# A change to a kernel

A Trainium2 kernel in raw Bass. Each change is traced through the code before it is run; then its result is given, and at the end why.

## The inputs

From the reference program:

~~~python
D_MODEL = 1024
BATCH = 1
SEQ = 256
DEPTH = 2
N_MIXERS = 2
CONV_WIDTH = 31
SSM_GROUP = 16
SSM_GROUPS = D_MODEL // SSM_GROUP
SSM_STATE = 64
DT_MIN = 1e-3
DT_MAX = 1e-1
D_FF_DENSE = 2816
N_EXPERTS = 8
TOP_K = 2
D_FF_EXPERT = 3584
NORM_EPS = 1e-6
N_CONV_LAYERS = (DEPTH + 1) // 2
N_SSM_LAYERS = DEPTH // 2
kernel_name = "hybrid_conformer_s5_moe_adaln"
F32 = jnp.float32
~~~

The reference program's inputs, by name, type and shape:

~~~text
x: float32 [1, 256, 1024]
c: float32 [1, 1024]
mod_w: float32 [2, 1024, 6144]
mod_b: float32 [2, 6144]
norm1_g: float32 [2, 1024]
norm2_g: float32 [2, 1024]
conv_w_pw1: float32 [1, 1024, 2048]
conv_b_pw1: float32 [1, 2048]
conv_w_dw: float32 [1, 31, 1024]
conv_b_dw: float32 [1, 1024]
conv_ln_g: float32 [1, 1024]
conv_ln_b: float32 [1, 1024]
conv_w_pw2: float32 [1, 1024, 1024]
conv_b_pw2: float32 [1, 1024]
ssm_a_re: float32 [1, 64, 64]
ssm_a_im: float32 [1, 64, 64]
ssm_log_dt: float32 [1, 64]
ssm_b_re: float32 [1, 64, 64, 16]
ssm_b_im: float32 [1, 64, 64, 16]
ssm_c_re: float32 [1, 64, 16, 64]
ssm_c_im: float32 [1, 64, 16, 64]
ssm_d: float32 [1, 1024]
ssm_w_glu: float32 [1, 1024, 2048]
ssm_b_glu: float32 [1, 2048]
ffn_w_gate: float32 [1, 1024, 2816]
ffn_w_up: float32 [1, 1024, 2816]
ffn_w_down: float32 [1, 2816, 1024]
moe_w_router: float32 [1, 1024, 8]
moe_b_router: float32 [1, 8]
moe_w_gate: float32 [1, 8, 1024, 3584]
moe_w_up: float32 [1, 8, 1024, 3584]
moe_w_down: float32 [1, 8, 3584, 1024]
final_norm_g: float32 [1024]
~~~

## The kernel

This version passes the check below. Parts that the changes do not touch are left out, as marked.

~~~python
from contextlib import ExitStack
import numpy as np
import concourse.bass as bass
from concourse import mybir
F32 = mybir.dt.float32
F32R = mybir.dt.float32r
I32 = mybir.dt.int32
ACT = mybir.ActivationFunctionType
ALU = mybir.AluOpType
AX = mybir.AxisListType
P = 128
D, T, DEPTH = 1024, 256, 2
KC = D // P
TB = T // P
TAPS = 31
GROUPS, GC, NS = 64, 16, 64
TILES = GROUPS * NS // P
FD, FE, NE = 2816, 3584, 8
# ... lines 19 to 57 stand in the diff
def expert_halves():
    out = []
# ... lines 60 to 64 left out
HALVES = expert_halves()
# ... lines 66 to 70 left out
HW = 2048
# ... lines 72 to 77 left out
MAX_ITEMS = NE + 3
# ... lines 79 to 83 left out
ROWS = {}
# ... lines 85 to 93 left out
        ROWS[_n] = (_tile, _r, _k)
        _r += _k
ROW_TILES = [96, 128, TAPS * KC - 128, 112, 96]
def trunk(nc, x, c, mod_w, mod_b, norm1_g, norm2_g, w_pw1, b_pw1, w_dw, b_dw, ln_g, ln_b, w_pw2,
# ... lines 98 to 100 left out
    with ctx:
        BASE = 16512
        def at(name, shape, offset, dtype=F32):
            return nc.alloc_sbuf_tensor_at(name, shape, dtype, offset=BASE + offset)
        def sem(name):
            return ctx.enter_context(nc.semaphore(name))
        KB = 1024
        ring = at("ring", [P, RAW_SLOTS * HW], 0)
        LOW = 80 * KB
        bbT = [at(f"bbT_{n}", [P, KC, P], LOW + 4 * KB * n) for n, _ in enumerate("ri")]
        cT = [at(f"cT_{n}", [P, KC, P], LOW + 8 * KB + 4 * KB * n) for n, _ in enumerate("ri")]
        modacc = at("modacc", [P, 2, 512], LOW + 16 * KB)
# ... lines 113 to 116 left out
        B = 112 * KB
        x_tok = at("x_tok", [P, TB, D], B)
        PAD = T + TAPS - 1
        upad = at("upad", [P, KC, PAD], B + 8 * KB)
        conv = at("conv", [P, KC, T], B + 17 * KB + 512)
        rows = at("rows", [P, len(ROW_TILES), P], B + 26 * KB)
# ... lines 123 to 138 left out
        hT = at("hT", [P, KC, T], 176 * KB)
        yT = at("yT", [P, KC, T], 184 * KB)
        xe_hi = at("xe_hi", [P, KC, P], 176 * KB, F32R)
        xe_lo = at("xe_lo", [P, KC, P], 180 * KB, F32R)
        hh = at("hh", [P, 2, 4, P], 184 * KB, F32R)
        hl = at("hl", [P, 2, 4, P], 188 * KB, F32R)
        M = 192 * KB
        ident = at("ident", [P, P], M)
        ones = at("ones", [P, P], M + 512)
# ... lines 148 to 159 stand in the diff
        tmp = at("tmp", [P, 2, 512], M + 11072)
        silu_g = at("silu_g", [P, 512], M + 11072)
        hid_e = at("hid_e", [P, 512], M + 13120)
        rt = at("rt", [P, 12, TB, NE], M + 4256)
        tri = at("tri", [P, P], M + 6976)
        iota_s = at("iota_s", [P, P], M + 6976 + 512)
        wr = at("wr", [P, KC, NE], B)
        R = M + 15168
        logit = at("logit", [P, TB, NE], R)
        items = at("items", [P, MAX_ITEMS + 1, 4], R + 64)
# ... lines 170 to 174 left out
        ldt_rows = at("ldt_rows", [P, 4], R + 416)
        psum = [ctx.enter_context(nc.psum_tensor(f"bank{n}", [P, 512], F32)) for n in range(8)]
        def col(name, i=0):
            tile, r, _ = ROWS[name]
            return cols[:, tile, r + i:r + i + 1]
        def colv(name, i, n):
            tile, r, _ = ROWS[name]
            return cols[:, tile, r + i:r + i + n]
        def dw(tap, kc):
            r = tap * KC + kc
            return cols[:, 1 + r // P, r % P:r % P + 1]
        def early(n, parts):
            s = slot_of(n)
            return ring[:, s * 4096:(s + 1) * 4096].rearrange("p (k n) -> p k n", k=parts)
        x_in, rows_in, s5_in, wr_in, fg_in, out_done = (
            sem(n) for n in ("x_in", "rows_in", "s5_in", "wr_in", "fg_in", "out_done"))
        arr = [sem(f"arr{n}") for n in range(EARLY_SLOTS)]
# ... lines 192 to 201 stand in the diff
        pair_done, sig_ready, pair_used = sem("pair_done"), sem("sig_ready"), sem("pair_used")
        conv_ready, mean_sum, cent_ready = sem("conv_ready"), sem("mean_sum"), sem("cent_ready")
# ... lines 204 to 210 stand in the diff
        act_own, pool_own = sem("act_own"), sem("pool_own")
        ones_pad = sem("ones_pad")
        bu_done, bu_used, scan_ready, prod_d, prod_p, prod_used, ys_pre, z_ready = (
            sem(n) for n in ("bu_done", "bu_used", "scan_ready", "prod_d", "prod_p", "prod_used",
                             "ys_pre", "z_ready"))
        log_done, rank_done, mask_ready, diag_ready, g2_done = (
            sem(n) for n in ("log_done", "rank_done", "mask_ready", "diag_ready", "g2_done"))
        tok_t, tok_c, exp2_in, exp2 = sem("tok_t"), sem("tok_c"), sem("exp2_in"), sem("exp2")
        items_ready, g2row_ready = sem("items_ready"), sem("g2row_ready")
        raw_in = [sem(f"raw_in{n}") for n in range(RAW_SLOTS)]
        hi_ready, lo_ready, hi_used, lo_used = (sem(n) for n in ("hi_ready", "lo_ready", "hi_used", "lo_used"))
        s_ready, he_ready, t_done, hh_ready, hl_ready = (
            sem(n) for n in ("s_ready", "he_ready", "t_done", "hh_ready", "hl_ready"))
        yx_ready, comb_done, comb_used = (sem(n) for n in ("yx_ready", "comb_done", "comb_used"))
        sel_ready, selg_ready, selg_t, selgT_ready = (sem(n) for n in ("sel_ready", "selg_ready", "selg_t", "selgT_ready"))
        gath_done, xh_ready, xl_ready = sem("gath_done"), sem("xh_ready"), sem("xl_ready")
        fin_var, fin_std, fin_ready = (sem(n) for n in ("fin_var", "fin_std", "fin_ready"))
        selgT_zero, now_ready, acc_half = sem("selgT_zero"), sem("now_ready"), sem("acc_half")
        block = ctx.enter_context(nc.Block())
# ... lines 230 to 254 stand in the diff
                    w = w_pw1 if kind == "pw1" else w_glu
                    for g in range(2):
                        src = w[0, :, g * D + i * 256:g * D + (i + 1) * 256]
                        sp.dma_start(early(n, KC)[:, :, g * 256:(g + 1) * 256],
                                     src.rearrange("(k p) n -> p k n", p=P)).then_inc(a, 16)
                elif kind == "gu":
# ... lines 261 to 264 left out
                elif kind == "pw2":
                    src = w_pw2[0, :, i * 512:(i + 1) * 512]
                    sp.dma_start(early(n, KC), src.rearrange("(k p) n -> p k n", p=P)).then_inc(a, 16)
                else:
                    src = w_down[0, i * 256:(i + 1) * 256, :]
                    sp.dma_start(early(n, 4)[:, 0:2, :], src.rearrange("(k p) n -> p k n", p=P)).then_inc(a, 16)
            def half(e, n):
                kind, j, h = HALVES[n]
                s = n % RAW_SLOTS
                e1 = bass.ds(e, 1)
                if kind == "D":
                    src = e_down[0, e1, j * 512 + h * 256:j * 512 + (h + 1) * 256, :]
                    src = src.rearrange("e (k p) n -> p (e k) n", p=P)
                    dst = ring[:, s * HW:(s + 1) * HW].rearrange("p (k n) -> p k n", k=2)
                else:
# ... lines 280 to 282 left out
                    dst = ring[:, s * HW:(s + 1) * HW].rearrange("p (k n) -> p k n", k=4)
# ... lines 284 to 315 left out
        def _(pool):
# ... lines 317 to 357 left out
            pool.wait_ge(pool_own, own + 1)
            pool.affine_select(out=tri[:, :], in_=tri[:, :], compare_op=ALU.is_ge, fill=0.0,
# ... lines 360 to 389 stand in the diff
                act.dma_start(craw[n][:, :, :], w[0].rearrange("g c s -> (g c) s").rearrange("(k p) s -> p k s", p=P)).then_inc(s5_in, 16)
            for n, k in enumerate(ROW_TILES):
                act.wait_ge(rows_t, 4 if n < 4 else 5)
# ... lines 393 to 402 stand in the diff
                    act.wait_ge(ready, first(kc))
                    act.activation(dst[:, kc, :], src[:, kc, :], ACT.Square).then_inc(sq_ready, 1)
            def root(k):
                act.wait_ge(var_ready, k + 1)
                act.activation(nrm[:, 1, :], nrm[:, 0, :], ACT.Sqrt).then_inc(std_ready, 1)
            def shifted(k, func, shift, src):
# ... lines 409 to 419 stand in the diff
                for n in range(KC):
                    act.wait_ge(pair_done, k0 + n + 1)
                    if k0 + n >= 2:
                        act.wait_ge(pair_used, k0 + n - 1)
                    act.activation(tmp[:, n % 2, 0:T], psum[4 + n % 2][:, T:2 * T], ACT.Sigmoid,
                                   bias=bias(n)).then_inc(sig_ready, 1)
            def s5_copies(ns):
                for n in ns:
                    act.wait_ge(blk_t, n + 1)
                    src = psum[n % 2][:, :].rearrange("p (k s) -> p k s", k=4)
                    dst = (bbT[n // 2] if n < 4 else cT[n // 2 - 2])[:, (n % 2) * 4:(n % 2) * 4 + 4, :]
# ... lines 431 to 439 stand in the diff
                if n >= 2:
                    act.wait_ge(h2_ready, n - 1)
                act.activation(tmp[:, n % 2, 0:T], psum[4 + n % 2][:, 0:T], ACT.Identity,
                               scale=mc(0, G1, n), bias=ab[:, 2, n:n + 1]).then_inc(pw2_tmp, 1)
            squares(hT, sq, h2_ready, lambda kc: kc + 1)
# ... lines 445 to 455 left out
            for b in range(FBLOCKS):
                for f in (2 * b, 2 * b + 1):
                    act.wait_ge(gu_done, f + 1)
# ... lines 459 to 473 stand in the diff
            squares(hT, sq_late, h4_ready, lambda kc: kc + 1)
            root(4)
            shifted(4, ACT.Identity, lambda kc: mc(1, SH2, kc), yT)
            act.wait_ge(exp2_in, 1)
            act.activation(rt[:, 4, :, 1], rt[:, 4, :, 0], ACT.Exp).then_inc(exp2, 1)
            for n in range(8):
                act.wait_ge(tok_t, n + 1)
                src = psum[n % 4][:, :]
                dst = (acc if n < 4 else y_tok)[:, (n // 2) % 2, (n % 2) * 512:(n % 2) * 512 + 512]
                act.activation(dst, src, ACT.Copy).then_inc(tok_c, 1)
            for n in range(2):
                act.wait_ge(g2_done, n + 1)
                act.activation(g2_row[:, n * 512:(n + 1) * 512], psum[4 + n][:, :], ACT.Copy).then_inc(g2row_ready, 1)
            for g in range(2):
                act.wait_ge(gath_done, g + 1)
                act.activation(xe_hi[:, 4 * g:4 * g + 4, :], psum[7][:, :].rearrange("p (k s) -> p k s", k=4),
                               ACT.Copy).then_inc(xh_ready, 1)
            act.wait_ge(items_ready, 1)
            total = act.value_load(count_i[0:1, 0:1], min_val=NE, max_val=MAX_ITEMS)
            with act.Fori(0, total) as i:
                for n in range(NH):
# ... lines 495 to 512 left out
                    if g is not None:
                        act.wait_ge(gath_done, i * 2 + g + 3)
                        act.activation(xe_hi[:, 4 * g:4 * g + 4, :],
                                       psum[7][:, :].rearrange("p (k s) -> p k s", k=4),
                                       ACT.Copy).then_inc(xh_ready, 1)
# ... lines 518 to 528 left out
        def _(v):
            links = [0]
            def link(ins):
                links[0] += 1
                ins.then_inc(chain, 1)
                v.wait_ge(chain, links[0])
            v.wait_ge(rows_in, 16 * len(ROWS))
            for g in range(2):
# ... lines 537 to 542 stand in the diff
                link(v.tensor_reduce(masks[:, g:g + 1], idv[:, g], axis=AX.XY, op=ALU.add))
            for g in range(2):
# ... lines 545 to 576 left out
            def variance(k, waited, sums):
                v.wait_ge(sum_ready, k + 1)
                v.tensor_scalar(nrm[:, 0, :], psum[7][:, 0:T], 1.0 / D, EPS, ALU.mult, ALU.add).then_inc(var_ready, 1)
# ... lines 580 to 584 left out
                link(v.scalar_tensor_tensor(nrm[:, 1, :], nrm[:, 1, :], 1.5, nrm[:, 2, :], ALU.add, ALU.mult))
            def scaled(dst, src, gain):
# ... lines 587 to 596 stand in the diff
                v.scalar_tensor_tensor(ab[:, o, :], mc(l, m), 1.0, colv(name, l * KC, KC),
                                       ALU.add, ALU.mult).then_inc(ab_ready, 1)
# ... lines 599 to 627 left out
            for n in range(2):
# ... lines 629 to 639 stand in the diff
                v.wait_ge(sig_ready, n + 1)
# ... lines 641 to 655 stand in the diff
            link(v.tensor_scalar(nrm[:, 2, :], psum[7][:, 0:T], 1.0 / D, None, ALU.mult))
            for kc in range(KC):
                v.tensor_tensor(conv[:, kc, :], conv[:, kc, :], nrm[:, 2, :], ALU.subtract).then_inc(cent_ready, 1)
            variance(1, None, None)
            rsqrt(1)
            scaled(conv, conv, lambda kc: col("ln_g", kc))
            for n in range(KC):
                v.wait_ge(pw2_tmp, n + 1)
                v.tensor_tensor(hT[:, n, :], hT[:, n, :], tmp[:, n % 2, 0:T], ALU.add).then_inc(h2_ready, 1)
            v.wait_ge(ab_ready, 3)
# ... lines 666 to 692 stand in the diff
                    if f >= 4:
# ... lines 694 to 704 stand in the diff
                    link(v.scalar_tensor_tensor(tabc[:, made, :], iota_t[:, :], sp5[:, 13, i:i + 1],
                                                tabs[:, made, :], ALU.mult, ALU.subtract))
                    link(v.scalar_tensor_tensor(tabc[:, made, :], iota_t[:, :], sp5[:, 14, i:i + 1],
# ... lines 708 to 723 stand in the diff
            v.wait_ge(tab_ready, TILES)
            ta, tb_ = tmp[:, 0, :], tmp[:, 1, :]
            for b in range(NB):
# ... lines 727 to 757 left out
                if b % 4 == 1 and b > 1:
                    mm = b // 4 - 1
                    v.wait_ge(prod_used, 4 * mm + 4)
                    for k in range(2):
                        kc = 2 * mm + k
                        v.scalar_tensor_tensor(yT[:, kc, :], yT[:, kc, :], col("ssm_d", kc),
                                               psum[4 + mm % 2][:, k * T:(k + 1) * T], ALU.mult, ALU.add).then_inc(ys_pre, 1)
            v.wait_ge(prod_used, NB)
            for k in range(2):
# ... lines 767 to 772 stand in the diff
                                       tmp[:, n % 2, 0:T], ALU.add, ALU.mult).then_inc(pair_used, 1)
                v.wait_ge(pair_used, KC + n + 1)
                v.scalar_tensor_tensor(hT[:, n, :], tmp[:, n % 2, T:2 * T], mc(1, G1, n), hT[:, n, :],
# ... lines 776 to 783 left out
            v.wait_ge(log_done, TB)
# ... lines 785 to 914 left out
        def _(pe):
            mm = nc.tensor.matmul
            pe.wait_ge(consts, 2)
            pe.wait_ge(rows_ready, 1)
            for n, k in enumerate(ROW_TILES):
                nc.tensor.transpose(psum[0 if n < 4 else 1][:, (n % 4) * P:(n % 4) * P + k], rows[0:k, n, :],
                                    ident[0:k, 0:k]).then_inc(rows_t, 1)
            pe.wait_ge(x_in, 32)
            for n in range(4):
                if n >= 2:
                    pe.wait_ge(h_ready, n - 1)
# ... lines 926 to 932 stand in the diff
                for kc in range(KC):
                    pe.wait_ge(ready, base + kc + 1)
                    ins = mm(psum[7][:, 0:T], ones[:, :], src[:, kc, :], start=kc == 0, stop=kc == KC - 1)
                ins.then_inc(done, 1)
            def pairs(kind, k0, ready):
                for n in range(KC):
                    t = WHERE[(kind, n // 2)]
                    if n % 2 == 0:
                        pe.wait_ge(arr[slot_of(t)], arrived_count(t))
# ... lines 942 to 944 left out
                    for kc in range(KC):
                        if n == 0:
                            pe.wait_ge(ready, kc + 1 if k0 == 0 else KC)
                        mm(psum[4 + n % 2][:, 0:T], w[:, kc, (n % 2) * P:(n % 2) * P + P], yT[:, kc, :],
                           start=kc == 0, stop=kc == KC - 1)
                    for kc in range(KC):
                        o = 256 + (n % 2) * P
# ... lines 952 to 987 stand in the diff
                    pe.wait_ge(blk_c, n - 1)
                src = bblk[n // 2] if n < 4 else cblk[n // 2 - 2]
                for k in range(4):
                    kc = (n % 2) * 4 + k
                    a = src[:, 4 * kc:4 * kc + 4, :].rearrange("p i c -> p (i c)") if n < 4 else src[:, kc, :]
                    ins = nc.tensor.transpose(psum[n % 2][:, k * P:(k + 1) * P], a, ident[:, :])
                ins.then_inc(blk_t, 1)
            sums(0, conv_ready, conv, mean_sum)
            pe.wait_ge(cent_ready, 1)
            sums(KC, sq_ready, sq, sum_ready)
            for n in range(KC):
                t = WHERE[("pw2", n // 4)]
                if n % 4 == 0:
                    pe.wait_ge(arr[slot_of(t)], arrived_count(t))
# ... lines 1002 to 1004 left out
                for kc in range(KC):
                    if n == 0:
                        pe.wait_ge(y_ready, KC + kc + 1)
# ... lines 1008 to 1011 left out
            def down(b):
                t = WHERE[("down", b)]
                pe.wait_ge(arr[slot_of(t)], arrived_count(t))
                w = early(t, 4)
# ... lines 1016 to 1022 stand in the diff
                                 hid[:, f % 4, :], start=f == 0 and n % 2 == 0, stop=f == 2 * FBLOCKS - 1,
                                 skip_group_check=True)
                    ins.then_inc(down_used, 1)
            for b in range(FBLOCKS):
                t = WHERE[("gu", b)]
                pe.wait_ge(arr[slot_of(t)], arrived_count(t))
                w = early(t, KC)
                for k in range(2):
# ... lines 1031 to 1033 left out
                    for g in range(2):
                        for kc in range(KC):
                            if f == 0 and g == 0:
                                pe.wait_ge(y_ready, 2 * KC + kc + 1)
                            o = g * 256 + k * P
# ... lines 1039 to 1050 stand in the diff
                if b >= 2:
                    pe.wait_ge(bu_used, b - 1)
                for k in range(2):
                    kc = 2 * m + k
                    pe.wait_ge(y_ready, 3 * KC + kc + 1)
# ... lines 1056 to 1060 left out
            def c_products(b):
                m, qq = b // 4, b % 4
                if qq == 0 and m >= 2:
                    pe.wait_ge(ys_pre, 2 * (m - 1))
                pe.wait_ge(prod_d, 2 * b + 2)
                pe.wait_ge(prod_p, 2 * b + 2)
                for k in range(2):
                    kc = 2 * m + k
                    for t in range(4):
                        ins = mm(psum[4 + m % 2][32 * qq:32 * qq + 32, k * T:(k + 1) * T],
                                 cT[t // 2][:, kc, 32 * qq:32 * qq + 32], prod[:, t, k, :],
                                 start=t == 0, stop=t == 3)
                ins.then_inc(prod_used, 1)
            b_products(0)
# ... lines 1075 to 1082 stand in the diff
                for kc in range(KC):
                    pe.wait_ge(y_ready, 4 * KC + kc + 1)
                    mm(psum[6][:, 64 * tb:64 * tb + NE], yT[:, kc, tb * P:(tb + 1) * P], wr[:, kc, :],
                       start=kc == 0, stop=False)
                mm(psum[6][:, 64 * tb:64 * tb + NE], ones[0:1, :], brow[0:1, :], start=False, stop=True).then_inc(log_done, 1)
# ... lines 1088 to 1101 left out
            mm(psum[6][:, 256:256 + NE], ones[:, :], rt[:, 2, 1, :], start=False, stop=True).then_inc(rank_done, 1)
# ... lines 1103 to 1128 left out
            def product(i, n):
                kind, j, h = HALVES[n]
# ... lines 1131 to 1140 left out
                else:
                    if n == 0:
                        pe.wait_ge(xl_ready, i * 2 + 2)
                    bank = psum[(0 if kind == "G" else 2) + j % 2]
# ... lines 1145 to 1199 left out
def kernel(**inputs):
# ... lines 1201 to 1206 left out
    for name in _INS:
        a = _np.ascontiguousarray(inputs[name])
        arrays[f"in_{name}_dram"] = a
        args.append(nc.dram_tensor(f"in_{name}_dram", a.shape, _mybir.dt.from_np(a.dtype),
                                   kind="ExternalInput").ap())
# ... lines 1212 to 1215 left out
~~~

## The check

Each version is built for the chip and then run in the instruction-level simulator with its race detector on. The run must end, and the outputs must be finite and agree with the reference within bounds. A version can fail by a data race, a semaphore race, a deadlock, NaN or inf, wrong values, a read of memory that it has not written, or a refusal by the build. The simulator fills memory that was never written with NaN and refuses most reads of bytes that still belong to an earlier tile.

## Change 1, to the kernel above

~~~diff
--- before.py
+++ after.py
@@ -19,39 +19,41 @@
 FBLOCKS = FD // 256
 EPS = 1e-6
 EARLY_SLOTS = 5
-MODS_AT = [0, 2, 1, 2, 1, 2, 1, 2, 1, 1, 1]
 SH1, SC1, G1, SH2, SC2, G2 = range(6)
+MOD_ORDER = [(0, SC1), (0, SH1), (0, G1), (0, SC2), (0, SH2), (0, G2),
+             (1, SC1), (1, SH1), (1, G1), (1, SC2), (1, SH2), (1, G2)]
+CONV_MODS, FFN_MODS, S5_MODS = 2, 6, 8
+FFN_MOD_BLOCKS = (2, 4, 6, 8)
 def early_stream():
-    tiles = [("mod", (0, v, h), "pe") for v in (SC1, SH1) for h in range(2)]
-    tiles += [("pw1", q, "pe") for q in range(4)]
-    tiles += [("mod", (0, v, h), "pe") for v in (G1, SC2, SH2) for h in range(2)]
-    tiles += [("pw2", q, "pe") for q in range(2)]
-    late = [("mod", (l, v, h), "dve") for l, v in
-            ((0, G2), (1, SC1), (1, SH1), (1, G1), (1, SC2), (1, SH2), (1, G2)) for h in range(2)]
+    mods = [("mod", 2 * k + h) for k in range(len(MOD_ORDER)) for h in range(2)]
+    tiles = mods[:2 * CONV_MODS]
+    tiles += [("pw1", q) for q in range(4)]
+    tiles += mods[2 * CONV_MODS:2 * FFN_MODS]
+    tiles += [("pw2", q) for q in range(2)]
+    late = mods[2 * FFN_MODS:2 * S5_MODS]
     for b in range(FBLOCKS):
-        tiles.append(("gu", b, "pe"))
+        tiles.append(("gu", b))
+        if b in FFN_MOD_BLOCKS:
+            tiles.append(late.pop(0))
         if b:
-            tiles.append(("down", b - 1, "pe"))
-        tiles += [late.pop(0) for _ in range(MODS_AT[b])]
-    tiles.append(("down", FBLOCKS - 1, "pe"))
-    tiles += [("glu", q, "pe") for q in range(4)]
+            tiles.append(("down", b - 1))
+    tiles.append(("down", FBLOCKS - 1))
+    tiles += mods[2 * S5_MODS:]
+    tiles += [("glu", q) for q in range(4)]
     assert not late
     return tiles
 STREAM = early_stream()
 SHIFT = -len(STREAM) % EARLY_SLOTS
-WHERE = {(k, i): n for n, (k, i, _) in enumerate(STREAM)}
+WHERE = {(k, i): n for n, (k, i) in enumerate(STREAM)}
 DMAS_OF = {"mod": 1, "pw1": 2, "pw2": 1, "gu": 2, "down": 1, "glu": 2}
 def slot_of(n):
     return (n + SHIFT) % EARLY_SLOTS
 def arrived_count(n):
     return 16 * sum(DMAS_OF[STREAM[m][0]] for m in range(n + 1) if slot_of(m) == slot_of(n))
-LATE_MODS = [i for k, i, who in STREAM if who == "dve"]
-EARLY_MODS = [i for k, i, who in STREAM if k == "mod" and who == "pe"]
 def consumed(n):
-    kind, i, who = STREAM[n]
-    if kind == "mod":
-        return ("modacc_ready", LATE_MODS.index(i) + 1) if who == "dve" else ("modp", EARLY_MODS.index(i) + 1)
-    return {"pw1": ("pair_done", 2 * i + 2), "glu": ("pair_done", KC + 2 * i + 2),
+    kind, i = STREAM[n]
+    return {"mod": ("mod_part", i + 1),
+            "pw1": ("pair_done", 2 * i + 2), "glu": ("pair_done", KC + 2 * i + 2),
             "pw2": ("pw2_done", 4 * i + 4), "gu": ("gu_done", 2 * i + 2),
             "down": ("down_used", 2 * i + 2)}[kind]
 FT = FE // 512
@@ -148,12 +150,16 @@
         cols = at("cols", [P, len(ROW_TILES), P], M + 1024)
         modc = at("modc", [P, DEPTH * 6, KC], M + 3584)
         ab = at("ab", [P, 8, KC], M + 3968)
-        cond = at("cond", [P, KC], M + 4224)
+        cond = at("cond", [P, KC, 32], B + 61 * KB)
+        cond_late = at("cond_late", [P, KC, 32], M + 1024 + 512)
+        sum_col = at("sum_col", [P, 1], M + 4224)
+        modraw = at("modraw", [P, DEPTH * 6, KC], M + 15616)
         sp5 = at("sp5", [P, 20, TILES], M + 4256)
         sp5i = at("sp5i", [P, TILES], M + 6816, I32)
         masks = at("masks", [P, 4], M + 6944)
         iota_t = at("iota_t", [P, T], M + 6976)
         nrm = at("nrm", [P, 3, T], M + 8000)
+        modacc_s5 = at("modacc_s5", [P, 512], M + 8000)
         sel = at("sel", [P, TB, P], M + 8000)
         selg = at("selg", [P, TB, P], M + 9024)
         selgT = at("selgT", [P, T], M + 10048)
@@ -192,10 +198,10 @@
         consts = sem("consts")
         rows_ready = sem("rows_ready")
         rows_t, cols_ready = sem("rows_t"), sem("cols_ready")
-        cond_ready = sem("cond_ready")
+        cond_ready, sum_col_ready = sem("cond_ready"), sem("sum_col_ready")
         x_t, h_ready = sem("x_t"), sem("h_ready")
-        modp, modc_ready = sem("modp"), sem("modc_ready")
-        modacc_ready = sem("modacc_ready")
+        mod_part, mod_acc, mod_sum, mod_raw, modc_ready = (
+            sem(n) for n in ("mod_part", "mod_acc", "mod_sum", "mod_raw", "modc_ready"))
         ab_ready = sem("ab_ready")
         sq_ready, sum_ready, var_ready, std_ready = (sem(n) for n in ("sq_ready", "sum_ready", "var_ready", "std_ready"))
         raw_ready, y_ready = sem("raw_ready"), sem("y_ready")
@@ -204,7 +210,7 @@
         pw2_done, pw2_tmp, h2_ready = sem("pw2_done"), sem("pw2_tmp"), sem("h2_ready")
         gu_done, gsil, hid_ready, down_used = (sem(n) for n in ("gu_done", "gsil", "hid_ready", "down_used"))
         h3_ready, h4_ready = sem("h3_ready"), sem("h4_ready")
-        chain = sem("chain")
+        chain, tap = sem("chain"), sem("tap")
         blk_ready, blk_t, blk_c = sem("blk_ready"), sem("blk_t"), sem("blk_c")
         trig_in, trig, trig_out = sem("trig_in"), sem("trig"), sem("trig_out")
         rnd_ready, frac_ready, sin_ready, tab_ready = (sem(n) for n in ("rnd_ready", "frac_ready", "sin_ready", "tab_ready"))
@@ -230,25 +236,53 @@
         S5_TABLE_ORDER = [(2 * m + k) * 4 + q for m in range(4) for q in range(4) for k in range(2)]
         TABLES_AT = [0, 4, 4] + [3] * 8
         NB = 16
-        MOD_ORDER = [(0, SC1), (0, SH1), (0, G1), (0, SC2), (0, SH2),
-                     (0, G2), (1, SC1), (1, SH1), (1, G1), (1, SC2), (1, SH2), (1, G2)]
-        PE_MODS = 5
-        MOD_BANK = [6, 3, 6, 2, 3, 7, 6, 7, 6, 7, 6, 7]
+        def mod_place(m):
+            if m < 2 * FFN_MODS:
+                return psum[3 + 3 * (m % 2)], psum[2], modacc[:, m % 2, :].rearrange("p (a n) -> p a n", a=2)
+            if m < 2 * S5_MODS:
+                return psum[6], psum[7], tmp[:, :, T:2 * T]
+            return psum[6], psum[7], modacc_s5[:, :].rearrange("p (a n) -> p a n", a=2)
         def mc(l, v, kc=None):
             a = modc[:, l * 6 + v, :]
             return a if kc is None else a[:, kc:kc + 1]
-        CONSUMED = {"modacc_ready": modacc_ready, "modp": modp, "pair_done": pair_done,
+        CONSUMED = {"mod_part": mod_part, "pair_done": pair_done,
                     "pw2_done": pw2_done, "gu_done": gu_done, "down_used": down_used}
+        dwr = w_dw[0].rearrange("t (k p) -> (t k) p", p=P)
+        row_srcs = {
+            "mod_b": mod_b.rearrange("l (k p) -> (l k) p", p=P),
+            "dw_lo": dwr[0:P, :], "dw_hi": dwr[P:TAPS * KC, :],
+            "c": c.rearrange("a (k p) -> (a k) p", p=P),
+            "norm1_g": norm1_g.rearrange("l (k p) -> (l k) p", p=P),
+            "norm2_g": norm2_g.rearrange("l (k p) -> (l k) p", p=P),
+            "b_pw1": b_pw1.rearrange("a (k p) -> (a k) p", p=P),
+            "b_dw": b_dw.rearrange("a (k p) -> (a k) p", p=P),
+            "ln_g": ln_g.rearrange("a (k p) -> (a k) p", p=P),
+            "ln_b": ln_b.rearrange("a (k p) -> (a k) p", p=P),
+            "b_pw2": b_pw2.rearrange("a (k p) -> (a k) p", p=P),
+            "ssm_d": ssm_d.rearrange("a (k p) -> (a k) p", p=P),
+            "b_glu": b_glu.rearrange("a (k p) -> (a k) p", p=P),
+            "a_re": a_re[0].rearrange("(i g) s -> i (g s)", g=2),
+            "a_im": a_im[0].rearrange("(i g) s -> i (g s)", g=2),
+            "log_dt": log_dt[0].rearrange("(i g) -> i g", g=2),
+        }
+        ROW_NAMES = sorted(ROWS, key=lambda name: name != "c")
+        def load_rows(eng, names):
+            for name in names:
+                tile, r, k = ROWS[name]
+                dst = ldt_rows[r:r + k, 0:2] if name == "log_dt" else rows[r:r + k, tile, :]
+                eng.dma_start(dst, row_srcs[name]).then_inc(rows_in, 16)
         @block.sync
         def _(sp):
-            for n, (kind, i, who) in enumerate(STREAM):
+            sp.dma_start(x_tok[:, 0, :], x[0, 0:P, :]).then_inc(x_in, 16)
+            load_rows(sp, ROW_NAMES[1::2])
+            for n, (kind, i) in enumerate(STREAM):
                 prev = n - EARLY_SLOTS
                 if prev >= 0:
                     name, count = consumed(prev)
                     sp.wait_ge(CONSUMED[name], count)
                 a = arr[slot_of(n)]
                 if kind == "mod":
-                    l, v, h = i
+                    (l, v), h = MOD_ORDER[i // 2], i % 2
                     src = mod_w[l, :, v * D + h * 512:v * D + (h + 1) * 512]
                     sp.dma_start(early(n, KC), src.rearrange("(k p) n -> p k n", p=P)).then_inc(a, 16)
                 elif kind in ("pw1", "glu"):
@@ -360,30 +394,8 @@
                                base=0, pattern=[[1, P]], channel_multiplier=-1).then_inc(consts, 1)
         @block.scalar
         def _(act):
-            for tb in range(TB):
-                act.dma_start(x_tok[:, tb, :], x[0, tb * P:(tb + 1) * P, :]).then_inc(x_in, 16)
-            dwr = w_dw[0].rearrange("t (k p) -> (t k) p", p=P)
-            srcs = {
-                "mod_b": mod_b.rearrange("l (k p) -> (l k) p", p=P),
-                "dw_lo": dwr[0:P, :], "dw_hi": dwr[P:TAPS * KC, :],
-                "c": c.rearrange("a (k p) -> (a k) p", p=P),
-                "norm1_g": norm1_g.rearrange("l (k p) -> (l k) p", p=P),
-                "norm2_g": norm2_g.rearrange("l (k p) -> (l k) p", p=P),
-                "b_pw1": b_pw1.rearrange("a (k p) -> (a k) p", p=P),
-                "b_dw": b_dw.rearrange("a (k p) -> (a k) p", p=P),
-                "ln_g": ln_g.rearrange("a (k p) -> (a k) p", p=P),
-                "ln_b": ln_b.rearrange("a (k p) -> (a k) p", p=P),
-                "b_pw2": b_pw2.rearrange("a (k p) -> (a k) p", p=P),
-                "ssm_d": ssm_d.rearrange("a (k p) -> (a k) p", p=P),
-                "b_glu": b_glu.rearrange("a (k p) -> (a k) p", p=P),
-                "a_re": a_re[0].rearrange("(i g) s -> i (g s)", g=2),
-                "a_im": a_im[0].rearrange("(i g) s -> i (g s)", g=2),
-                "log_dt": log_dt[0].rearrange("(i g) -> i g", g=2),
-            }
-            for name, (tile, r, k) in ROWS.items():
-                w = 2 if name == "log_dt" else P
-                act.dma_start(rows[r:r + k, tile, 0:w] if name != "log_dt" else ldt_rows[64:96, 0:2],
-                              srcs[name]).then_inc(rows_in, 16)
+            load_rows(act, ROW_NAMES[0::2])
+            act.dma_start(x_tok[:, 1, :], x[0, P:2 * P, :]).then_inc(x_in, 16)
             for n, w in enumerate((b_re, b_im)):
                 act.dma_start(braw[n][:, :, :], w[0].rearrange("g s c -> (g s) c").rearrange("(i p) c -> p i c", p=P)).then_inc(s5_in, 16)
             for n, w in enumerate((c_re, c_im)):
@@ -393,10 +405,11 @@
                 act.activation(cols[:, n, 0:k], psum[0 if n < 4 else 1][:, (n % 4) * P:(n % 4) * P + k],
                                ACT.Copy).then_inc(cols_ready, 1)
             act.wait_ge(cols_ready, 4)
-            act.activation(cond[:, :], colv("c", 0, KC), ACT.Silu).then_inc(cond_ready, 1)
+            act.activation(cond[:, :, :], colv("c", 0, KC).unsqueeze(2).broadcast_to([P, KC, 32]),
+                           ACT.Silu).then_inc(cond_ready, 1)
             for n in range(4):
                 act.wait_ge(x_t, n + 1)
-                act.activation(hT[:, 2 * n:2 * n + 2, :], psum[2 + n % 2][:, :].rearrange("p (k t) -> p k t", k=2),
+                act.activation(hT[:, 2 * n:2 * n + 2, :], psum[4 + n % 2][:, :].rearrange("p (k t) -> p k t", k=2),
                                ACT.Copy).then_inc(h_ready, 1)
             def squares(src, dst, ready, first):
                 for kc in range(KC):
@@ -409,11 +422,24 @@
                 for kc in range(KC):
                     act.wait_ge(raw_ready, k * KC + kc + 1)
                     act.activation(yT[:, kc, :], src[:, kc, :], func, bias=shift(kc)).then_inc(y_ready, 1)
+            def mod_copy(m):
+                act.wait_ge(mod_part, m + 1)
+                bank, _, dst = mod_place(m)
+                if m >= 2:
+                    act.wait_ge(mod_sum, m - 1)
+                act.activation(dst, bank[:, :].rearrange("p (a n) -> p a n", a=2), ACT.Copy).then_inc(mod_acc, 1)
+            def mod_vector(k):
+                act.wait_ge(mod_sum, 2 * k + 2)
+                act.activation(modraw[:, k, :], mod_place(2 * k)[1][:, 0:KC], ACT.Copy).then_inc(mod_raw, 1)
             squares(hT, sq, h_ready, lambda kc: kc // 2 + 1)
             root(0)
             act.wait_ge(trig_in, 1)
             act.activation(sp5[:, 11, :], sp5[:, 8, :], ACT.Sin).then_inc(trig, 1)
             act.activation(sp5[:, 12, :], sp5[:, 8, :], ACT.Sin, scale=0.5).then_inc(trig, 1)
+            for k in range(CONV_MODS):
+                mod_copy(2 * k)
+                mod_copy(2 * k + 1)
+                mod_vector(k)
             act.wait_ge(modc_ready, 2)
             shifted(0, ACT.Identity, lambda kc: mc(0, SH1, kc), yT)
             def sigmoids(k0, bias):
@@ -431,9 +457,14 @@
                     act.activation(dst, src, ACT.Copy).then_inc(blk_c, 1)
             sigmoids(0, lambda n: col("b_pw1", KC + n))
             s5_copies(range(8))
+            for k in range(CONV_MODS, FFN_MODS):
+                mod_copy(2 * k)
+                mod_copy(2 * k + 1)
+                mod_vector(k)
             squares(conv, sq, cent_ready, lambda kc: kc + 1)
             root(1)
             shifted(1, ACT.Silu, lambda kc: col("ln_b", kc), conv)
+            act.activation(cond_late[:, :, :], cond[:, :, :], ACT.Copy).then_inc(cond_ready, 1)
             act.wait_ge(ab_ready, 3)
             for n in range(KC):
                 act.wait_ge(pw2_done, n + 1)
@@ -459,15 +490,27 @@
                     if f >= 2:
                         act.wait_ge(hid_ready, f - 1)
                     act.activation(tmp[:, f % 2, 0:T], psum[4 + f % 2][:, 0:T], ACT.Silu).then_inc(gsil, 1)
+                if b in FFN_MOD_BLOCKS:
+                    m = 2 * FFN_MODS + FFN_MOD_BLOCKS.index(b)
+                    mod_copy(m)
                 for _ in range(TABLES_AT[b]):
                     sin_tables(made)
                     made += 1
+                if b in FFN_MOD_BLOCKS and m % 2:
+                    mod_vector(m // 2)
             squares(hT, sq, h3_ready, lambda kc: kc + 1)
             root(3)
             shifted(3, ACT.Identity, lambda kc: mc(1, SH1, kc), yT)
-            for kc in range(KC):
-                act.wait_ge(ys_pre, kc + 1)
-                act.activation(yT[:, kc, :], yT[:, kc, :], ACT.Gelu_apprx_tanh).then_inc(z_ready, 1)
+            kc = 0
+            for b in range(NB):
+                if b % 2 == 0:
+                    mod_copy(2 * S5_MODS + b // 2)
+                    if b % 4 == 2:
+                        mod_vector(S5_MODS + b // 4)
+                for _ in range(2 * (b in (5, 9, 13)) + 2 * (b == NB - 1)):
+                    act.wait_ge(ys_pre, kc + 1)
+                    act.activation(yT[:, kc, :], yT[:, kc, :], ACT.Gelu_apprx_tanh).then_inc(z_ready, 1)
+                    kc += 1
             sigmoids(KC, lambda n: col("b_glu", KC + n))
             act.dma_start(wr[:, :, :], w_router[0].rearrange("(k p) e -> p k e", p=P)).then_inc(wr_in, 16)
             act.dma_start(brow[:, :], b_router).then_inc(wr_in, 16)
@@ -537,6 +580,7 @@
                 ins = v.tensor_copy(rows[64:96, 4, g * NS:(g + 1) * NS],
                                     ldt_rows[64:96, g:g + 1].broadcast_to([32, NS]))
             ins.then_inc(rows_ready, 1)
+            v.memset(sum_col[:, :], 1.0 / 32).then_inc(sum_col_ready, 1)
             v.wait_ge(consts, 2)
             idv = ident[:, :].rearrange("p (a g c) -> p g a c", g=2, c=GC)
             for g in range(2):
@@ -587,10 +631,10 @@
                 for kc in range(KC):
                     v.scalar_tensor_tensor(dst[:, kc, :], src[:, kc, :], gain(kc), nrm[:, 1, :],
                                            ALU.mult, ALU.mult).then_inc(raw_ready, 1)
-            def mod_evac(k):
+            def mod_bias(k):
                 l, m = MOD_ORDER[k]
-                v.wait_ge(modp, 2 * k + 2)
-                v.tensor_tensor(mc(l, m), psum[MOD_BANK[k]][:, 0:KC], colv("mod_b", (l * 6 + m) * KC, KC),
+                v.wait_ge(mod_raw, k + 1)
+                v.tensor_tensor(mc(l, m), modraw[:, k, :], colv("mod_b", (l * 6 + m) * KC, KC),
                                 ALU.add).then_inc(modc_ready, 1)
                 v.wait_ge(modc_ready, k + 1)
             def gain_cols(o, l, m, name):
@@ -629,11 +673,11 @@
                 for g in range(2):
                     v.tensor_scalar(cblk[n][:, :, g * NS:(g + 1) * NS], craw[n][:, :, :],
                                     masks[:, 2 * n + g:2 * n + g + 1], None, ALU.mult).then_inc(blk_ready, 1)
-            mod_evac(0)
+            mod_bias(0)
             gain_cols(0, 0, SC1, "norm1_g")
             v.wait_ge(ab_ready, 1)
             scaled(yT, hT, lambda kc: ab[:, 0, kc:kc + 1])
-            mod_evac(1)
+            mod_bias(1)
             v.wait_ge(ones_pad, 1)
             v.wait_ge(x_t, 4)
             for n in range(KC):
@@ -641,15 +685,17 @@
                 v.scalar_tensor_tensor(upad[:, n, TAPS - 1:PAD], psum[4 + n % 2][:, 0:T], col("b_pw1", n),
                                        tmp[:, n % 2, 0:T], ALU.add, ALU.mult).then_inc(pair_used, 1)
                 v.wait_ge(pair_used, n + 1)
-                link(v.tensor_scalar(conv[:, n, :], upad[:, n, 0:T], dw(0, n), col("b_dw", n), ALU.mult, ALU.add))
-                for k in range(1, TAPS):
-                    ins = v.scalar_tensor_tensor(conv[:, n, :], upad[:, n, k:k + T], dw(k, n),
-                                                 conv[:, n, :], ALU.mult, ALU.add)
-                    if k < TAPS - 1:
-                        link(ins)
-                ins.then_inc(conv_ready, 1)
-            for k in (2, 3, 4):
-                mod_evac(k)
+                even, odd = conv[:, n, :], tmp[:, n % 2, T:2 * T]
+                v.tensor_scalar(even, upad[:, n, 0:T], dw(0, n), col("b_dw", n), ALU.mult, ALU.add).then_inc(tap, 1)
+                v.tensor_scalar(odd, upad[:, n, 1:1 + T], dw(1, n), None, ALU.mult).then_inc(tap, 1)
+                for k in range(2, TAPS):
+                    o = odd if k % 2 else even
+                    v.wait_ge(tap, n * TAPS + k - 1)
+                    v.scalar_tensor_tensor(o, upad[:, n, k:k + T], dw(k, n), o, ALU.mult, ALU.add).then_inc(tap, 1)
+                v.wait_ge(tap, (n + 1) * TAPS)
+                v.tensor_tensor(even, even, odd, ALU.add).then_inc(conv_ready, 1)
+            for k in range(CONV_MODS, FFN_MODS):
+                mod_bias(k)
             v.tensor_tensor(ab[:, 2, :], mc(0, G1), colv("b_pw2", 0, KC), ALU.mult).then_inc(ab_ready, 1)
             gain_cols(1, 0, SC2, "norm2_g")
             v.wait_ge(mean_sum, 1)
@@ -666,27 +712,7 @@
             variance(2, None, None)
             rsqrt(2)
             scaled(yT, hT, lambda kc: ab[:, 1, kc:kc + 1])
-            mods = [i for k, i, w in STREAM if w == "dve"]
-            done_mods = [0]
-            def mod_tile():
-                m = done_mods[0]
-                done_mods[0] += 1
-                n = WHERE[("mod", mods[m])]
-                w = early(n, KC)
-                v.wait_ge(arr[slot_of(n)], arrived_count(n))
-                if m >= 2:
-                    v.wait_ge(modp, 2 * PE_MODS + m - 1)
-                dst = modacc[:, m % 2, :]
-                link(v.tensor_scalar(dst, w[:, 0, :], cond[:, 0:1], None, ALU.mult))
-                for kc in range(1, KC):
-                    ins = v.scalar_tensor_tensor(dst, w[:, kc, :], cond[:, kc:kc + 1], dst, ALU.mult, ALU.add)
-                    if kc < KC - 1:
-                        link(ins)
-                    else:
-                        ins.then_inc(modacc_ready, 1)
             made = 0
-            v.wait_ge(cond_ready, 1)
-            evacs = 0
             for b in range(FBLOCKS):
                 for f in (2 * b, 2 * b + 1):
                     v.wait_ge(gsil, f + 1)
@@ -694,11 +720,6 @@
                         v.wait_ge(down_used, f - 3)
                     v.tensor_tensor(hid[:, f % 4, :], psum[4 + f % 2][:, T:2 * T], tmp[:, f % 2, 0:T],
                                     ALU.mult).then_inc(hid_ready, 1)
-                while evacs < done_mods[0] // 2:
-                    mod_evac(PE_MODS + evacs)
-                    evacs += 1
-                for _ in range(MODS_AT[b]):
-                    mod_tile()
                 for _ in range(TABLES_AT[b]):
                     i = S5_TABLE_ORDER[made]
                     v.wait_ge(rnd_ready, made + 1)
@@ -708,16 +729,14 @@
                                                 tabc[:, made, :], ALU.mult, ALU.add))
                     v.tensor_scalar(tabc[:, made, :], tabc[:, made, :], -0.5, 0.5, ALU.max, ALU.min).then_inc(frac_ready, 1)
                     made += 1
-            while evacs < 7:
-                mod_evac(PE_MODS + evacs)
-                evacs += 1
+            for k in range(FFN_MODS, S5_MODS):
+                mod_bias(k)
             gain_cols(3, 1, SC1, "norm1_g")
-            gain_cols(4, 1, SC2, "norm2_g")
             v.wait_ge(down_used, 2 * FBLOCKS)
             for n in range(KC):
                 v.scalar_tensor_tensor(hT[:, n, :], psum[n // 2][:, (n % 2) * T:(n % 2) * T + T], mc(0, G2, n),
                                        hT[:, n, :], ALU.mult, ALU.add).then_inc(h3_ready, 1)
-            v.wait_ge(ab_ready, 5)
+            v.wait_ge(ab_ready, 4)
             variance(3, None, None)
             rsqrt(3)
             scaled(yT, hT, lambda kc: ab[:, 3, kc:kc + 1])
@@ -767,6 +786,10 @@
                 kc = 6 + k
                 v.scalar_tensor_tensor(yT[:, kc, :], yT[:, kc, :], col("ssm_d", kc),
                                        psum[5][:, k * T:(k + 1) * T], ALU.mult, ALU.add).then_inc(ys_pre, 1)
+            for k in range(S5_MODS, len(MOD_ORDER)):
+                mod_bias(k)
+            gain_cols(4, 1, SC2, "norm2_g")
+            v.wait_ge(ab_ready, 5)
             for n in range(KC):
                 v.wait_ge(sig_ready, KC + n + 1)
                 v.scalar_tensor_tensor(tmp[:, n % 2, T:2 * T], psum[4 + n % 2][:, 0:T], col("b_glu", n),
@@ -926,7 +949,7 @@
                 for k in range(2):
                     for tb in range(TB):
                         kc = 2 * n + k
-                        ins = nc.tensor.transpose(psum[2 + n % 2][:, k * T + tb * P:k * T + (tb + 1) * P],
+                        ins = nc.tensor.transpose(psum[4 + n % 2][:, k * T + tb * P:k * T + (tb + 1) * P],
                                                   x_tok[:, tb, kc * P:(kc + 1) * P], ident[:, :])
                 ins.then_inc(x_t, 1)
             def sums(base, ready, src, done):
@@ -952,36 +975,42 @@
                         ins = mm(psum[4 + n % 2][:, T:2 * T], w[:, kc, o:o + P], yT[:, kc, :],
                                  start=kc == 0, stop=kc == KC - 1)
                     ins.then_inc(pair_done, 1)
-            def mod_columns(k):
-                l, m = MOD_ORDER[k]
-                for h in range(2):
-                    n = WHERE[("mod", (l, m, h))]
-                    pe.wait_ge(arr[slot_of(n)], arrived_count(n))
-                    w = early(n, KC)
-                    for o in range(4):
-                        for kc in range(KC):
-                            ins = mm(psum[MOD_BANK[k]][:, 4 * h + o:4 * h + o + 1],
-                                     w[:, kc, o * P:(o + 1) * P], cond[:, kc:kc + 1],
-                                     start=kc == 0, stop=kc == KC - 1)
-                    ins.then_inc(modp, 1)
+            def mod_partial(m):
+                n = WHERE[("mod", m)]
+                bank = mod_place(m)[0]
+                pe.wait_ge(arr[slot_of(n)], arrived_count(n))
+                if m >= 2:
+                    pe.wait_ge(mod_acc, m - 1 if 2 <= m < 2 * FFN_MODS else m)
+                w, cc = early(n, KC), cond if m < 2 * FFN_MODS else cond_late
+                for first in (True, False):
+                    for j in range(4):
+                        kc = 2 * j + (not first)
+                        ins = mm(bank[32 * j:32 * j + 32, :], cc[:, kc, :], w[:, kc, :],
+                                 start=first, stop=not first)
+                ins.then_inc(mod_part, 1)
             def mod_sums(m):
-                k, h = PE_MODS + m // 2, m % 2
-                if h == 0:
-                    pe.wait_ge(modc_ready, k - 1)
-                pe.wait_ge(modacc_ready, m + 1)
+                _, bank, part = mod_place(m)
+                k, h = m // 2, m % 2
+                if k and h == 0:
+                    pe.wait_ge(mod_raw, k)
+                pe.wait_ge(mod_acc, m + 1)
                 for o in range(4):
-                    ins = mm(psum[MOD_BANK[k]][:, 4 * h + o:4 * h + o + 1], modacc[:, h, o * P:(o + 1) * P],
-                             ones[:, 0:1], start=True, stop=True)
-                ins.then_inc(modp, 1)
+                    ins = mm(bank[:, 4 * h + o:4 * h + o + 1], part[:, o // 2, (o % 2) * P:(o % 2) * P + P],
+                             sum_col[:, :], start=True, stop=True)
+                ins.then_inc(mod_sum, 1)
+            def mod_tiles(first, last):
+                mod_partial(first)
+                for m in range(first, last):
+                    if m + 1 < last:
+                        mod_partial(m + 1)
+                    mod_sums(m)
             sums(0, sq_ready, sq, sum_ready)
             pe.wait_ge(cond_ready, 1)
-            mod_columns(0)
+            pe.wait_ge(sum_col_ready, 1)
+            mod_tiles(0, 2 * CONV_MODS)
             pe.wait_ge(h_ready, 4)
-            mod_columns(1)
             pairs("pw1", 0, y_ready)
-            pe.wait_ge(modc_ready, 2)
-            for k in (2, 3, 4):
-                mod_columns(k)
+            mod_tiles(2 * CONV_MODS, 2 * FFN_MODS)
             pe.wait_ge(blk_ready, 8)
             for n in range(8):
                 if n >= 2:
@@ -1016,7 +1045,7 @@
                 for k in range(2):
                     f = 2 * b + k
                     if f == 0:
-                        pe.wait_ge(modc_ready, PE_MODS)
+                        pe.wait_ge(mod_raw, FFN_MODS)
                     pe.wait_ge(hid_ready, f + 1)
                     for n in range(KC):
                         ins = mm(psum[n // 2][:, (n % 2) * T:(n % 2) * T + T], w[:, k, n * P:(n + 1) * P],
@@ -1039,12 +1068,17 @@
                             ins = mm(psum[4 + f % 2][:, g * T:(g + 1) * T], w[:, kc, o:o + P], yT[:, kc, :],
                                      start=kc == 0, stop=kc == KC - 1)
                     ins.then_inc(gu_done, 1)
-                for m in range(sum(MODS_AT[:max(b - 1, 0)]), sum(MODS_AT[:b])):
-                    mod_sums(m)
+                if b in FFN_MOD_BLOCKS:
+                    m = 2 * FFN_MODS + FFN_MOD_BLOCKS.index(b)
+                    pe.wait_ge(cond_ready, 2)
+                    pe.wait_ge(var_ready, 3)
+                    mod_partial(m)
                 if b:
                     down(b - 1)
-            mod_sums(sum(MODS_AT) - 1)
+                if b in FFN_MOD_BLOCKS:
+                    mod_sums(m)
             down(FBLOCKS - 1)
+            pe.wait_ge(mod_raw, S5_MODS)
             sums(3 * KC, sq_ready, sq, sum_ready)
             def b_products(b):
                 m, qq = b // 4, b % 4
@@ -1075,8 +1109,15 @@
             for b in range(NB):
                 if b + 1 < NB:
                     b_products(b + 1)
+                if b % 2 == 0:
+                    if b == 0:
+                        pe.wait_ge(y_ready, 4 * KC)
+                    mod_partial(2 * S5_MODS + b // 2)
                 c_products(b)
+                if b % 2 == 0:
+                    mod_sums(2 * S5_MODS + b // 2)
             pairs("glu", KC, z_ready)
+            pe.wait_ge(mod_raw, len(MOD_ORDER))
             sums(4 * KC, sq_ready, sq_late, sum_ready)
             pe.wait_ge(wr_in, 32)
             for tb in range(TB):
~~~

### Trace

1. The hunks in order.
 - Header: `MOD_ORDER` gains thresholds `CONV_MODS, FFN_MODS, S5_MODS = 2, 6, 8`. All 24 half-tiles ("mod", m) are consumed on `mod_part`.
 - Buffers: `cond` becomes [P,8,32] at B+61 KB. `cond_late`, `sum_col`, `modraw` and `modacc_s5` are added.
 - Semaphores: `modp` and `modacc_ready` go. `mod_part`, `mod_acc`, `mod_sum`, `mod_raw`, `sum_col_ready` and `tap` come.
 - Loads: row and x loads are split over the SP and ACT queues.
 - ACT: x copies read banks 4/5. `mod_copy` and `mod_vector` appear at four places, and the GELU loop is interleaved.
 - DVE: `mod_bias` replaces `mod_evac`, the convolution has even and odd chains, and the DVE mod tiles are removed.
 - PE: `mod_partial` writes banks 3/6 (later 6), `mod_sums` writes bank 2 (later 7), and calls are placed in each phase.

2. Loads. `ROW_NAMES[1::2]` on SP and `[0::2]` on ACT cover every name once, so `rows_in` still reaches 16 * len(ROWS). `x_in` gets 16 from each queue, and `pe.wait_ge(x_in, 32)` needs both in full. The row of `log_dt` within its tile is on lines left out; its old destination was 64:96.

3. Space. `modraw` takes 12*8*4 = 384 bytes from M+15616. M = 196608, so its end is 212608, plus BASE 16512 = 229120, against 229376 bytes of a partition: 256 bytes remain. `ldt_rows` ends at M+15600, below it. `sum_col` sits in the old `cond` bytes and is written by the memset before `sum_col_ready`, which PE waits on.

4. Does `cond_late` destroy live columns? It starts at M+1536 and takes 1024 bytes, which are `cols` tiles 1 and 2. By `dw`, those hold the tap weights. ACT writes it after `shifted(1, ...)`, whose waits on `raw_ready` up to 16 follow the DVE convolution, and DVE waited on `tap` to (n+1)*TAPS. The weights are dead by then. What else lies at B+61 KB is left out.

5. Arithmetic of a mod tile. `mod_partial` gives 32 equal rows per quadrant, each covering two kc values. `mod_sums` multiplies by 1/32 and adds the 128 partitions, so every kc counts once. Operands are [128,32] by [128,512] into [32,512], one bank. The four open groups lie in different quadrants; the Trainium skill's PSUM page makes groups in different quadrants of a bank independent. Each quadrant's first matmul has start, so the sum is right.

6. First phase, `mod_tiles(0, 4)`. The PE order is P0, P1, S0, P2, S1, P3, S2, S3. P2 waits `mod_acc` >= 1 and bank 3 was read by copy 0, which suits. S0 waits `mod_acc` 1. ACT, after `root(0)` and the two Sin calls, runs copy 0 (`mod_part` 1), copy 1 (`mod_part` 2), `mod_vector(0)` (`mod_sum` 2), then copies 2 and 3.
 - S1 needs `mod_acc` 2, which ACT gives before `mod_vector(0)`.
 - P3 waits `mod_acc` 2 as well.
 - S2 has k=1, h=0 and waits `mod_raw` 1, given by `mod_vector(0)`.
 
 This phase ends with `mod_part` 4, `mod_acc` 4, `mod_sum` 4, `mod_raw` 2.

7. Between the phases. DVE takes `mod_raw` 1, scales `yT`, then takes `mod_raw` 2. ACT waits `modc_ready` 2 and runs `shifted(0)`, so PE's `pairs("pw1", 0, y_ready)` goes forward. ACT's `sigmoids(0, ...)` answers `pair_done` 1 to 8, needing `pair_used` up to 6 from DVE's convolution loop. DVE's new `tap` waits, n*TAPS + k - 1, count instructions already issued two earlier in the loop (n=0, k=2: 1; n=7, k=30: 246 of 247). They close on DVE alone.

8. Second phase, `mod_tiles(4, 12)`. PE's printed order is:
 `pairs("pw1", 0, y_ready)`
 `mod_tiles(2 * CONV_MODS, 2 * FFN_MODS)`
 `pe.wait_ge(blk_ready, 8)`
 and then the loop of eight block transposes with `ins.then_inc(blk_t, 1)`.
 ACT's printed order is:
 `sigmoids(0, ...)`
 `s5_copies(range(8))`
 `for k in range(CONV_MODS, FFN_MODS): mod_copy(2 * k) ...`.
 Question: do these two orders meet?

9. By hand. PE issues P4: `mod_acc` >= 3 holds at 4. P5: `mod_acc` >= 4 holds. S4: k=2, h=0, `mod_raw` 2 holds; then `pe.wait_ge(mod_acc, m + 1)` is `mod_acc` >= 5. The value is 4. The fifth increment comes from `mod_copy(4)` on ACT.

10. ACT at that time. After the sigmoids it enters `s5_copies`, with n=0: `act.wait_ge(blk_t, 1)`. `blk_t` is 0. Its only printed increment is in PE's block-transpose loop, after `mod_tiles(4, 12)` returns. PE stands in S4 inside that call. ACT therefore waits for PE's transposes, and PE waits for ACT's `mod_copy(4)`. Each wait stands ahead of the other's increment in its own queue.

11. Can something else break the cycle? `mod_acc` is incremented only in `mod_copy`, called on ACT. The transposes need PE. In the old code PE's `mod_columns` calls in this stretch waited for arrivals and `modc_ready` 2 but for no ACT copy, so ACT's `s5_copies` were harmless there. Both stretches are printed in full at these lines, so no unseen line stands between. DVE then stops too, in `mod_bias(2)` on `mod_raw` 3.

12. Remaining places. For m >= 12 the single `tmp[:, :, T:2*T]` buffer is guarded by `mod_sum` >= m-1 only, but copy 13 waits `mod_part` 14, whose matmul follows S12 on PE; the TensorE page says MATMULs complete in order, which closes it. Bank 7 in the FFN phase: `pe.wait_ge(var_ready, 3)` comes after DVE's read. Bank 7 in the S5 phase: `mod_raw` 12 precedes `sums(4 * KC)`. `modacc_s5` over `nrm` is written after ACT has seen `raw_ready` 32. None of these is reached in this version.

13. Weighing. The operands seen are legal, and no printed line before the second mod phase shows a race. The circular wait between PE's `mod_acc` >= 5 and ACT's `blk_t` >= 1 holds on every schedule, since it follows from program order on both queues. The forecast is that the run stops there with PE, ACT and DVE waiting.

Verdict before the run: it deadlocks (chance of passing: 2 in 100).

### Result

The version deadlocked.

~~~text
DeadlockException: Deadlock detected!
simulate(): machine quiescent with 30 timeline(s) still parked — deadlock:
  core 0 I-1289: parked on SemWait { wait: SyncWait { sync_type: semaphore, id: 149, ant_name: Some("blk_t"), wait_mode: sem_ge_imm, wait_value: Some(1), wait_reg: None }, receive_overhead_ns: 8 }
  core 0 I-167: parked on SemWait { wait: SyncWait { sync_type: semaphore, id: 119, ant_name: Some("mod_part"), wait_mode: sem_ge_imm, wait_value: Some(7), wait_reg: None }, receive_overhead_ns: 0 }
  core 0 I-2875: parked on SemWait { wait: SyncWait { sync_type: semaphore, id: 122, ant_name: Some("mod_raw"), wait_mode: sem_ge_imm, wait_value: Some(3), wait_reg: None }, receive_overhead_ns: 7 }
[cut]
~~~

## Trying a fix

Steps 9 and 10 found the circular wait: `blk_t` 1 is ACT's wait in `s5_copies`. Of the other lines, `mod_part` 7 is SP's for recycling mod tile 6, `mod_raw` 3 DVE's in `mod_bias(2)`. The message is cut before PE. ACT must serve mods 4 to 11 before `s5_copies`.

~~~diff
--- before.py
+++ after.py
@@ -457,9 +457,9 @@
                     act.activation(dst, src, ACT.Copy).then_inc(blk_c, 1)
             sigmoids(0, lambda n: col("b_pw1", KC + n))
-            s5_copies(range(8))
             for k in range(CONV_MODS, FFN_MODS):
                 mod_copy(2 * k)
                 mod_copy(2 * k + 1)
                 mod_vector(k)
+            s5_copies(range(8))
             squares(conv, sq, cent_ready, lambda kc: kc + 1)
             root(1)
~~~

ACT now meets PE's order: pairs, mods 4 to 11, block transposes, then the sums over `conv`. No count or byte changes, and banks 2, 3 and 6 stay apart from banks 0 and 1. The later mod calls in the FFN and S5 loops trace as free of cycles. The risk is what the deadlock hid: overlaps at B+61 KB, the banks of `b_products`, and single-buffered `tmp` and `modacc_s5`, partly on left-out lines. Chance of passing: 80 in 100.

The patched version passed the check.

The run confirms that the deadlock is gone and no second fault shows in the check; the patched version was not run on a chip. The patch cures the fault without an added wait. It gives up the old place of the copies, now behind eight mod copies on ACT. "ACT must serve mods 4 to 11 before `s5_copies`" is false as a must: moving PE's second `mod_tiles` call below its block transposes matches the queues too.

## Why change 1 failed

The rule comes from the code: each queue runs its waits in program order, so two increments that each stand behind a wait for the other can neither come first. A chip would hang too, since these are the kernel's own semaphores and queues; not run.

The trace in hindsight. The forecast before the first run was right. Steps 8 to 11 decided it: S4 waiting for `mod_acc` >= 5 against ACT's `blk_t` >= 1.

Step 12 is false in "For m >= 12 the single `tmp[:, :, T:2*T]` buffer": `mod_place` gives `tmp` only to m 12 to 15, and m 16 to 23 go to `modacc_s5`. The argument of the step serves that buffer as well.

Step 2 left the row of `log_dt` open, and step 4 what else lies at B+61 KB, since those lines are left out. The patched version leaves these places unchanged and passes, so within this check both doubts are settled.

To carry over. When work on one engine is changed to need a round trip through a second engine, compare the program order of the two queues around it, and of any third queue that links them. The orders may differ, as long as the waits close no cycle: no queue may wait for an increment that, directly or through other queues, can come only after that queue has passed this wait.
